# A change to a kernel

A Trainium2 kernel in Tile. Each change is traced through the code before it is run; then its result is given, and at the end why.

## The inputs

From the reference program:

~~~python
D_MODEL = 1024
BATCH = 1
SEQ = 256
DEPTH = 2
HEAD_DIM = 64
HEADS_A = 8
HEADS_B = 8
HEADS_C = 8
WIDTH = HEADS_A * HEAD_DIM
N_BRANCH = 3
ROPE_DIM = HEAD_DIM // 4
ROPE_THETA = 500000.0
MOBA_BLOCK = 256
MOBA_TOPK = 3
MOBA_Q_CHUNK = 32
IDX_HEADS = 8
IDX_DIM = 64
DSA_TOPK_MAX = 256
Q_BLOCK = 128
RMS_EPS = 1e-6
SECTION_SIZES = (
    WIDTH, WIDTH, WIDTH, WIDTH,
    WIDTH, WIDTH, WIDTH, WIDTH,
    WIDTH, WIDTH, WIDTH, WIDTH,
    IDX_HEADS * IDX_DIM, IDX_DIM, IDX_HEADS,
    HEADS_C,
    N_BRANCH * D_MODEL,
)
D_IN = sum(SECTION_SIZES)
SPLIT_POINTS = tuple(int(v) for v in np.cumsum(SECTION_SIZES)[:-1])
GRID_W = 64
CTX_LEN = 256
N_FOURIER_GROUPS = 4
FOURIER_GROUP_DIM = D_MODEL // 8
FOURIER_WIDTH = N_FOURIER_GROUPS * FOURIER_GROUP_DIM
N_SGU_HEADS = 4
SGU_HEAD_DIM = D_MODEL // 8
SGU_WIDTH = N_SGU_HEADS * SGU_HEAD_DIM
CHUNK = 128
EVEN_IN_WIDTH = FOURIER_WIDTH + 2 * SGU_WIDTH
EVEN_OUT_WIDTH = FOURIER_WIDTH + SGU_WIDTH
NA_HEADS = 16
def setup_inputs(seed=0):
    out = dict(first_inputs(seed))
    for name, value in second_inputs(seed + 1).items():
        if name != "x":
            out[name + "_2"] = value
    return out
def setup_inputs(seed=0):
    import zlib
    import numpy as np
    out = dict(_drawn_inputs(seed))
    spreads = {}
    factors = {'norm_gain': 3.842,
     'even_b_s_2': 3.418,
     'odd_q_g_2': 8.0,
     'odd_k_g_2': 8.0,
     'odd_rpb_2': 38.052,
     'ffn_conv_b_2': 8.0}
    for name, (base, spread) in spreads.items():
        noise = np.random.default_rng([zlib.crc32(name.encode()), seed]).standard_normal(out[name].shape)
        drawn = base * np.exp(spread * noise) if base else spread * noise
        out[name] = __import__('jax').numpy.asarray(drawn.astype(out[name].dtype))
    for name, factor in factors.items():
        out[name] = (out[name] * factor).astype(out[name].dtype)
    return out
~~~

## The kernel

This version passes the check below.

~~~python
from contextlib import ExitStack
import numpy as np
import concourse.bass as bass
import concourse.tile as tile
from concourse import mybir
from concourse._compat import with_exitstack
F32 = mybir.dt.float32
F32R = mybir.dt.float32r
I32 = mybir.dt.int32
AF = mybir.ActivationFunctionType
ALU = mybir.AluOpType
AX = mybir.AxisListType
PSUM = bass.MemoryType.PSUM
P = 128
D = 1024
S = 256
KD = D // P
NEG = -1e30
BIG = 3.0e38
FF = 2816
NF = FF // P
NH = NF // 2
EPS = 1e-6
_C = {}
_CN = 0
def _col(name, n):
    global _CN
    _C[name] = (_CN, n)
    _CN += n
for _n, _w in (
    ("ident", 128), ("cos", 32), ("sin", 32), ("m0", 128), ("m1", 256), ("tri", 128), ("ones", 128),
    ("win", 64), ("chan", 256), ("tokc", 512), ("toks", 512),
):
    _col(_n, _w)
_C1 = _C["chan"][0]
def shape_constants():
    c = {n: np.zeros((P, w), np.float64) for n, (_, w) in _C.items()}
    p = np.arange(P)
    c["ident"][:] = np.eye(P)
    inv = np.power(np.float32(500000.0), -np.arange(0, 16, 2, dtype=np.float32) / np.float32(16))
    ang = (np.arange(S, dtype=np.float32)[:, None] * inv[None, :]).astype(np.float32).astype(np.float64)
    for t in range(2):
        a = ang[t * P:(t + 1) * P]
        c["cos"][:, t * 16:t * 16 + 16] = np.concatenate([np.cos(a), np.cos(a)], 1)
        c["sin"][:, t * 16:t * 16 + 16] = np.concatenate([-np.sin(a), np.sin(a)], 1)
    c["m0"][:] = np.where(p[None, :] <= p[:, None], 0.0, NEG)
    c["m1"][:] = np.where(np.arange(S)[None, :] <= p[:, None] + P, 0.0, NEG)
    c["tri"][:] = (p[:, None] <= p[None, :]).astype(np.float64)
    c["ones"][:] = 1.0
    qc = p % 64
    start = np.clip(qc - 8, 0, 48)[:, None]
    kc = np.arange(64)[None, :]
    c["win"][:] = np.where((kc >= start) & (kc < start + 16), 0.0, NEG)
    w = 2 * np.pi * np.outer(p, p) / P
    c["chan"][:, :P] = np.cos(w)
    c["chan"][:, P:] = np.sin(w)
    tt = np.arange(S)
    w = 2 * np.pi * np.outer(tt, tt) / S
    o = 1.0 / np.sqrt(S * P)
    for t in range(2):
        c["tokc"][:, t * S:(t + 1) * S] = np.cos(w[t * P:(t + 1) * P]) * o
        c["toks"][:, t * S:(t + 1) * S] = -np.sin(w[t * P:(t + 1) * P]) * o
    return np.concatenate([c[n] for n in _C], 1).astype(np.float32)
_V = {}
_VN = 0
for _n, _w in (
    ("ng0", 8), ("ng1", 8), ("n1g0", 8), ("n1g1", 8), ("n2g0", 8), ("n2g1", 8),
    ("c", 16), ("qg", 1), ("kg", 1),
    ("cw00", 22), ("cw01", 22), ("cw02", 22), ("cb0", 22),
    ("cw10", 22), ("cw11", 22), ("cw12", 22), ("cb1", 22),
):
    _V[_n] = (_VN, _w)
    _VN += _w
@with_exitstack
def tile_model(ctx: ExitStack, tc: tile.TileContext, A: dict, out: bass.AP, dbg=None):
    nc = tc.nc
    PE, ACT, DVE, POOL, SP = nc.tensor, nc.scalar, nc.vector, nc.gpsimd, nc.sync
    cp = ctx.enter_context(tc.tile_pool(name="cp", bufs=1))
    wp = ctx.enter_context(tc.tile_pool(name="wp", bufs=1))
    sp = ctx.enter_context(tc.tile_pool(name="sp", bufs=1))
    dp = ctx.enter_context(tc.tile_pool(name="dp", bufs=1, space=bass.MemoryType.DRAM))
    pm = ctx.enter_context(tc.tile_pool(name="pm", bufs=1, space=PSUM))
    px = ctx.enter_context(tc.tile_pool(name="px", bufs=1, space=PSUM))
    turn = [None]
    def ps_mm(name):
        if turn[0] is not None:
            turn[0] += 1
            if turn[0] % 4 == 0:
                return px.tile([P, 512], F32, tag="x", bufs=1, name=name)
        return pm.tile([P, 512], F32, tag="mm", bufs=3, name=name)
    def ps_at(name):
        return pm.tile([P, 512], F32, tag="at", bufs=2, name=name)
    def ps_tr(name):
        return pm.tile([P, 512], F32, tag="tr", bufs=2, name=name)
    cst = cp.tile([P, _C1], F32, name="cst")
    vec = cp.tile([P, _VN], F32, name="vec")
    x_sb = cp.tile([P, 2, D], F32, name="x_sb")
    SP.dma_start(x_sb, A["x"].rearrange("(t p) d -> p t d", p=P))
    SP.dma_start(vec, A["vec"])
    SP.dma_start(cst, A["cst"][:, :_C1])
    def C(name, a=0, b=None):
        o, w = _C[name]
        return cst[:, o + a:o + (w if b is None else b)]
    def C2(t, name, a=0, b=None):
        o, w = _C[name]
        return t[:, o - _C1 + a:o - _C1 + (w if b is None else b)]
    def V(name, a=0, b=None):
        o, w = _V[name]
        return vec[:, o + a:o + (w if b is None else b)]
    ident = C("ident")
    uid = [0]
    def nm(s):
        uid[0] += 1
        return f"{s}{uid[0]}"
    def piece(src):
        _, nk, cn = src.shape
        raw = wp.tile([P, nk, cn], F32, tag="raw", bufs=3, name=nm("raw"))
        SP.dma_start(raw, src)
        hi = wp.tile([P, nk, cn], F32R, tag="whi", bufs=5, name=nm("whi"))
        lo = wp.tile([P, nk, cn], F32R, tag="wlo", bufs=5, name=nm("wlo"))
        ACT.activation(hi, raw, AF.Copy)
        DVE.tensor_sub(lo, raw, hi.bitcast(F32))
        return hi, lo, nk
    filler = [None]
    def fill(n=1):
        for _ in range(n):
            if filler[0] is not None and next(filler[0], 0) == 0:
                filler[0] = None
    def chunk(src, step=2):
        kt = src.shape[1]
        return [piece(src[:, k:min(k + step, kt), :]) for k in range(0, kt, step)]
    def mm_tok(ps, pieces, xh, xl, tsl):
        kt = sum(n for _, _, n in pieces)
        k = 0
        for hi, lo, nk in pieces:
            for i in range(nk):
                PE.matmul(ps, xh[:, k, tsl], hi[:, i, :], start=k == 0, stop=False)
                PE.matmul(ps, xh[:, k, tsl], lo[:, i, :], start=False, stop=False)
                PE.matmul(ps, xl[:, k, tsl], hi[:, i, :], start=False, stop=k == kt - 1)
                k += 1
    def mm_feat(ps, pieces, m, xh, xl):
        kt = sum(n for _, _, n in pieces)
        k = 0
        msl = slice(m * P, (m + 1) * P)
        for hi, lo, nk in pieces:
            for i in range(nk):
                PE.matmul(ps, hi[:, i, msl], xh[:, k, :], start=k == 0, stop=False)
                PE.matmul(ps, hi[:, i, msl], xl[:, k, :], start=False, stop=False)
                PE.matmul(ps, lo[:, i, msl], xh[:, k, :], start=False, stop=k == kt - 1)
                k += 1
    def rsqrt(v, n):
        i = sp.tile([P, n], I32, tag="rni", bufs=2, name=nm("rsi"))
        y = sp.tile([P, n], F32, tag="rny", bufs=4, name=nm("rsy"))
        t = sp.tile([P, n], F32, tag="rnt", bufs=2, name=nm("rst"))
        DVE.tensor_scalar(i, v.bitcast(I32), 1, None, op0=ALU.arith_shift_right)
        DVE.tensor_scalar(y.bitcast(I32), i, -1.0, float(0x5F3759DF), op0=ALU.mult, op1=ALU.add)
        for _ in range(3):
            DVE.tensor_mul(t, y, y)
            DVE.scalar_tensor_tensor(t, t, -0.5, v, op0=ALU.mult, op1=ALU.mult)
            DVE.scalar_tensor_tensor(y, t, 1.5, y, op0=ALU.add, op1=ALU.mult)
        return y
    class Row:
        def __init__(self, ap):
            self.ap = ap
            self.ss = None
        def square(self, n):
            if n == 0:
                self.ss = sp.tile([P, 2], F32, tag="rss", bufs=8, name=nm("rss"))
                self.u = sp.tile([P, 1], F32, tag="rsu", bufs=8, name=nm("rsu"))
            junk = sp.tile([P, 512], F32, tag="t512", bufs=4, name=nm("junk"))
            ACT.activation(junk, self.ap[:, n * 512:n * 512 + 512], AF.Square, accum_out=self.ss[:, n:n + 1])
            if n == 0:
                DVE.tensor_scalar(self.u, self.ss[:, 0:1], 1.0 / D, EPS, op0=ALU.mult, op1=ALU.add)
        def rstd(self):
            v = sp.tile([P, 1], F32, tag="rsv", bufs=4, name=nm("rsv"))
            w = sp.tile([P, 1], F32, tag="rsw", bufs=4, name=nm("rsw"))
            i = sp.tile([P, 1], I32, tag="rsi", bufs=4, name=nm("rsi"))
            y = sp.tile([P, 1], F32, tag="rsy", bufs=4, name=nm("rsy"))
            t = sp.tile([P, 1], F32, tag="rst", bufs=4, name=nm("rst"))
            DVE.scalar_tensor_tensor(v, self.ss[:, 1:2], 1.0 / D, self.u, op0=ALU.mult, op1=ALU.add)
            DVE.tensor_scalar(i, v.bitcast(I32), 1, None, op0=ALU.arith_shift_right)
            DVE.tensor_scalar(y.bitcast(I32), i, -1.0, float(0x5F3759DF), op0=ALU.mult, op1=ALU.add)
            DVE.tensor_scalar_mul(w, v, -0.5)
            for _ in range(3):
                DVE.scalar_tensor_tensor(t, y, w, y, op0=ALU.mult, op1=ALU.mult)
                DVE.scalar_tensor_tensor(y, t, 1.5, y, op0=ALU.add, op1=ALU.mult)
            return y
        def norm_T(self, gains, shifts, hh, hl, o):
            y = self.rstd()
            xs = sp.tile([P, D], F32, tag="big", bufs=2, name=nm("xs"))
            DVE.tensor_scalar_mul(xs, self.ap, y)
            for g in range(2):
                ps = ps_tr(nm("pT"))
                f = sp.tile([P, 4, P], F32, tag="t512", bufs=4, name=nm("hf"))
                for i in range(4):
                    k = 4 * g + i
                    PE.transpose(ps[:, i * P:(i + 1) * P], xs[:, k * P:(k + 1) * P], ident)
                for i in range(4):
                    k = 4 * g + i
                    if shifts is None:
                        ACT.activation(f[:, i, :], ps[:, i * P:(i + 1) * P], AF.Copy, scale=gains[:, k:k + 1])
                    else:
                        ACT.activation(f[:, i, :], ps[:, i * P:(i + 1) * P], AF.Identity, scale=gains[:, k:k + 1],
                                       bias=shifts[:, k:k + 1])
                hd = hh[:, 4 * g:4 * g + 4, o:o + P]
                DVE.tensor_copy(hd, f)
                DVE.tensor_sub(hl[:, 4 * g:4 * g + 4, o:o + P], f, hd.bitcast(F32))
    def split_to(hi, lo, src):
        ACT.activation(hi, src, AF.Copy)
        DVE.tensor_sub(lo, src, hi.bitcast(F32))
    modd = dp.tile([2, 2, 6 * D], F32, name="modd")
    def ada(layer, pool, cs):
        for g in range(6):
            s0 = g * 1024
            bias = pool.tile([P, 256], F32, tag="adab", bufs=1, name=nm("adab"))
            for j in range(4):
                SP.dma_start(bias[32 * j:32 * j + 2, :],
                             A["ada_b"][layer:layer + 1, s0 + j * 256:s0 + j * 256 + 256].broadcast_to([2, 256]))
            ps = px.tile([P, 512], F32, tag="x", bufs=1, name=nm("pada"))
            for k in range(KD):
                raw = pool.tile([P, 1024], F32, tag="adaw", bufs=2, name=nm("adaw"))
                SP.dma_start(raw, A["ada_w"][layer, g, :, k, :])
                for j in range(4):
                    PE.matmul(ps[32 * j:32 * j + 2, 0:256], cs[:, 2 * k:2 * k + 2], raw[:, j * 256:j * 256 + 256],
                              start=k == 0, stop=k == KD - 1, tile_position=(0, 32 * j))
                if k == KD - 1:
                    row = pool.tile([P, 256], F32, tag="adar", bufs=1, name=nm("adar"))
                    for j in range(4):
                        r = slice(32 * j, 32 * j + 2)
                        DVE.scalar_tensor_tensor(row[r, :], ps[r, 0:256], 0.5, bias[r, :], op0=ALU.mult, op1=ALU.add)
                        SP.dma_start(modd[layer, :, s0 + j * 256:s0 + j * 256 + 256], row[r, :])
                yield 1
    def block1(pa):
        fb = pa.tile([P, 2, 8], F32, name="fb")
        for l in range(2):
            SP.dma_start(fb[:, l, :], A["fbias"][l:l + 1, :].broadcast_to([P, 8]))
        one = pa.tile([P, 1], F32, name="one")
        DVE.memset(one, 1.0)
        cs = pa.tile([P, 16], F32, name="cs")
        ACT.activation(cs, V("c"), AF.Tanh, scale=0.5)
        DVE.scalar_tensor_tensor(cs, cs, 1.0, V("c"), op0=ALU.add, op1=ALU.mult)
        def rope(q3, t):
            h = q3.shape[1]
            tmp = pa.tile([P, 8, 16], F32, tag="rope", bufs=2, name=nm("rope"))[:, :h, :]
            cos = C("cos", t * 16, t * 16 + 16).unsqueeze(1).broadcast_to([P, h, 16])
            sin = C("sin", t * 16, t * 16 + 16).unsqueeze(1).broadcast_to([P, h, 16])
            DVE.tensor_mul(tmp[:, :, 0:8], q3[:, :, 8:16], sin[:, :, 0:8])
            DVE.tensor_mul(tmp[:, :, 8:16], q3[:, :, 0:8], sin[:, :, 8:16])
            DVE.tensor_mul(q3[:, :, 0:16], q3[:, :, 0:16], cos)
            DVE.tensor_add(q3[:, :, 0:16], q3[:, :, 0:16], tmp)
        def layer(l, hT, done):
            W = A["w_in"][l]
            hh, hl = hT
            def tok(t):
                return slice(t * P, (t + 1) * P)
            def heads_T(pieces, kind, scale, dst):
                for t in range(2):
                    ps = ps_mm(nm("pq"))
                    mm_tok(ps, pieces, hh, hl, tok(t))
                    ps2 = None
                    if kind in ("q", "k"):
                        qs = pa.tile([P, 8, 66], F32, tag="qs", bufs=2, name=nm("qs"))
                        ACT.activation(qs[:, :, 0:64], ps.rearrange("p (h d) -> p h d", h=8), AF.Copy, scale=scale)
                        ci = cum[:, t, :].unsqueeze(2)
                        if kind == "q":
                            POOL.memset(qs[:, :, 64:65], 1.0)
                            DVE.tensor_copy(qs[:, :, 65:66], ci)
                        else:
                            DVE.tensor_scalar_mul(qs[:, :, 64:65], ci, -1.0)
                            POOL.memset(qs[:, :, 65:66], 1.0)
                        for g in range(2):
                            ps2 = ps_tr(nm("pqT"))
                            for h in range(4):
                                PE.transpose(ps2[:66, h * P:(h + 1) * P], qs[:, g * 4 + h, :], ident)
                            DVE.tensor_copy(dst[:, g * 4:g * 4 + 4, tok(t)],
                                            ps2[:66, :].rearrange("p (h t) -> p h t", h=4))
                    else:
                        qs = pa.tile([P, 512], F32, tag="qs", bufs=2, name=nm("qs"))
                        ACT.activation(qs, ps, AF.Copy, scale=scale)
                        rope(qs.rearrange("p (h d) -> p h d", h=8), t)
                        ps2 = ps_tr(nm("pqT"))
                        for h in range(4):
                            PE.transpose(ps2[:, h * P:(h + 1) * P], qs[:, h * P:(h + 1) * P], ident)
                        DVE.tensor_copy(dst[:, :, tok(t)], ps2.rearrange("p (h t) -> p h t", h=4))
                fill()
            def values(pieces):
                v = pa.tile([P, 2, 512], F32, tag="v", bufs=2, name=nm("v"))
                for t in range(2):
                    ps = ps_mm(nm("pv"))
                    mm_tok(ps, pieces, hh, hl, tok(t))
                    ACT.activation(v[:, t, :], ps, AF.Copy)
                fill()
                return v
            def gates(pieces):
                g = pa.tile([P, 4, S], F32, tag="g", bufs=2, name=nm("g"))
                for m in range(0, 4, 2):
                    ps = ps_mm(nm("pg"))
                    mm_feat(ps[:, :S], pieces, m, hh, hl)
                    mm_feat(ps[:, S:], pieces, m + 1, hh, hl)
                    th = sp.tile([P, 512], F32, tag="t512", bufs=4, name=nm("th"))
                    ACT.activation(th, ps, AF.Tanh, scale=0.5)
                    DVE.scalar_tensor_tensor(g[:, m:m + 2, :].rearrange("p a t -> p (a t)"), th, 1.0, ps,
                                             op0=ALU.add, op1=ALU.mult)
                fill()
                return g
            def attend(qT, kT, v, g, mask0, mask1, oh, ol):
                wide = len(qT.shape) == 3 and qT.shape[1] == 8
                for hp in range(4):
                    mx = pa.tile([P, 4], F32, tag="mx", bufs=3, name=nm("mx"))
                    sm_ = pa.tile([P, 4], F32, tag="sum", bufs=3, name=nm("sum"))
                    pr = []
                    for j in range(2):
                        h = 2 * hp + j
                        if wide:
                            q_, k_ = qT[:, h, :], kT[:, h, :]
                        else:
                            q_, k_ = qT[64 * j:64 * j + 64, hp, :], kT[64 * j:64 * j + 64, hp, :]
                        ps = ps_at(nm("psc"))
                        PE.matmul(ps[:, 0:128], q_[:, 0:128], k_[:, 0:128], start=True, stop=True)
                        PE.matmul(ps[:, 128:384], q_[:, 128:256], k_, start=True, stop=True)
                        s_ = pa.tile([P, 384], F32, tag="s", bufs=3, name=nm("s"))
                        DVE.tensor_tensor_reduce(s_[:, 0:128], ps[:, 0:128], mask0, -1.0, BIG, ALU.add, ALU.min,
                                                 mx[:, 2 * j:2 * j + 1])
                        DVE.tensor_tensor_reduce(s_[:, 128:384], ps[:, 128:384], mask1, -1.0, BIG, ALU.add, ALU.min,
                                                 mx[:, 2 * j + 1:2 * j + 2])
                        for q, sl in ((0, slice(0, 128)), (1, slice(128, 384))):
                            ACT.activation(s_[:, sl], s_[:, sl], AF.Exp, scale=-1.0,
                                           bias=mx[:, 2 * j + q:2 * j + q + 1],
                                           accum_out=sm_[:, 2 * j + q:2 * j + q + 1])
                        pr.append(s_)
                    DVE.reciprocal(sm_, sm_)
                    pT = []
                    for j in range(2):
                        for q, sl in ((0, slice(0, 128)), (1, slice(128, 384))):
                            DVE.tensor_scalar_mul(pr[j][:, sl], pr[j][:, sl], sm_[:, 2 * j + q:2 * j + q + 1])
                        ps = ps_tr(nm("ppT"))
                        for b in range(3):
                            PE.transpose(ps[:, b * P:(b + 1) * P], pr[j][:, b * P:(b + 1) * P], ident)
                        t_ = pa.tile([P, 384], F32, tag="pT", bufs=3, name=nm("pT"))
                        ACT.activation(t_, ps[:, :384], AF.Copy)
                        pT.append(t_)
                    po = ps_at(nm("po"))
                    for j in range(2):
                        h = 2 * hp + j
                        PE.matmul(po[64 * j:64 * j + 64, 0:256], v[:, 0, h * 64:h * 64 + 64], pT[j][:, 0:256],
                                  start=True, stop=False)
                    for j in range(2):
                        h = 2 * hp + j
                        PE.matmul(po[64 * j:64 * j + 64, 128:256], v[:, 1, h * 64:h * 64 + 64], pT[j][:, 256:384],
                                  start=False, stop=True)
                    o = pa.tile([P, S], F32, tag="t256", bufs=4, name=nm("o"))
                    DVE.tensor_mul(o, po[:, :S], g[:, hp, :])
                    split_to(oh[:, hp, :], ol[:, hp, :], o)
            qki = pa.tile([P, 8, S], F32, tag="qk", bufs=3, name=nm("qki"))
            qi, ki = qki[:, 0:4, :], qki[:, 4, :]
            heads_T(chunk(W[12]), "rope", 1.0, qi)
            sw = chunk(A["w_sm"][l], 8)
            ps = ps_mm(nm("psm"))
            mm_feat(ps[:, :S], sw, 0, hh, hl)
            smT = pa.tile([P, S], F32, tag="t256", bufs=4, name=nm("smT"))
            ACT.activation(smT, ps[:, :S], AF.Copy)
            sm = pa.tile([P, 2, P], F32, tag="sm", name=nm("sm"))
            ps = ps_tr(nm("psm"))
            for t in range(2):
                PE.transpose(ps[:, tok(t)], smT[:, tok(t)], ident)
            DVE.tensor_copy(sm, ps[:, :S])
            wi = pa.tile([P, 2, 8], F32, tag="wi", name=nm("wi"))
            DVE.tensor_scalar_mul(wi, sm[:, :, 64:72], float(np.float32(8 ** -0.5 * 64 ** -0.5)))
            z = pa.tile([P, 2, 8], F32, tag="z", name=nm("z"))
            lf = pa.tile([P, 2, 8], F32, tag="lf", name=nm("lf"))
            az = pa.tile([P, 2, 8], F32, tag="az", name=nm("az"))
            DVE.tensor_tensor(z, sm[:, :, 72:80], fb[:, l, :].unsqueeze(1).broadcast_to([P, 2, 8]), op=ALU.add)
            DVE.tensor_scalar_min(lf, z, 0.0)
            DVE.scalar_tensor_tensor(az, lf, -2.0, z, op0=ALU.mult, op1=ALU.add)
            ACT.activation(az, az, AF.Exp, scale=-1.0)
            ACT.activation(az, az, AF.Ln, bias=one)
            DVE.tensor_sub(lf, lf, az)
            cum = pa.tile([P, 2, 8], F32, tag="cum", name=nm("cum"))
            ps = ps_tr(nm("pcum"))
            PE.matmul(ps[:, 0:8], C("tri"), lf[:, 0, :], start=True, stop=True)
            PE.matmul(ps[:, 8:16], C("ones"), lf[:, 0, :], start=True, stop=False)
            PE.matmul(ps[:, 8:16], C("tri"), lf[:, 1, :], start=False, stop=True)
            DVE.tensor_copy(cum, ps[:, 0:16])
            ps = ps_tr(nm("pki"))
            for t in range(2):
                rope(sm[:, t:t + 1, 0:16], t)
                dup = pa.tile([P, P], F32, tag="dup", bufs=2, name=nm("dup"))
                DVE.tensor_copy(dup[:, 0:64], sm[:, t, 0:64])
                DVE.tensor_copy(dup[:, 64:128], sm[:, t, 0:64])
                PE.transpose(ps[:, tok(t)], dup, ident)
            DVE.tensor_copy(ki, ps[:, :S])
            sel = []
            for t in range(2):
                n = (t + 1) * P
                cm = C("m0") if t == 0 else C("m1")
                acc = pa.tile([P, n], F32, tag=f"acc{t}", name=nm("acc"))
                DVE.memset(acc, 0.0)
                for h in range(8):
                    hs = slice(64 * (h % 2), 64 * (h % 2) + 64)
                    ps = ps_at(nm("pix"))[:, :n]
                    PE.matmul(ps, qi[hs, h // 2, tok(t)], ki[hs, :n], start=True, stop=True)
                    r = pa.tile([P, S], F32, tag="t256", bufs=4, name=nm("r"))[:, :n]
                    ACT.activation(r, ps, AF.Relu)
                    DVE.scalar_tensor_tensor(acc, r, wi[:, t, h:h + 1], acc, op0=ALU.mult, op1=ALU.add)
                DVE.tensor_add(acc, acc, cm)
                cur = acc
                for r in range(8):
                    m8 = pa.tile([P, 8], F32, tag="m8", bufs=2, name=nm("m8"))
                    DVE.max(m8, cur)
                    nxt = pa.tile([P, S], F32, tag="wk", bufs=2, name=nm("wk"))[:, :n]
                    DVE.match_replace(nxt, m8, cur, -BIG)
                    cur = nxt
                sl = pa.tile([P, n], F32, tag=f"sel{t}", name=nm("sel"))
                DVE.tensor_tensor(sl, cur, acc, op=ALU.is_equal)
                DVE.scalar_tensor_tensor(sl, sl, NEG, cm, op0=ALU.mult, op1=ALU.min)
                sel.append(sl)
            outs = []
            mh = ml = None
            for b in range(3):
                if b < 2:
                    qk = pa.tile([P, 8, S], F32, tag="qk", bufs=3, name=nm("qk"))
                    qT, kT = qk[:, 0:4, :], qk[:, 4:8, :]
                    heads_T(chunk(W[4 * b]), "rope", 0.125, qT)
                    heads_T(chunk(W[4 * b + 1]), "rope", 1.0, kT)
                else:
                    qT = pa.tile([P, 8, S], F32, tag="qk", bufs=3, name=nm("qT"))[:66]
                    kT = pa.tile([P, 8, S], F32, tag="qk", bufs=3, name=nm("kT"))[:66]
                    heads_T(chunk(W[4 * b]), "q", 0.125, qT)
                    heads_T(chunk(W[4 * b + 1]), "k", 1.0, kT)
                v = values(chunk(W[4 * b + 2]))
                g = gates(chunk(W[4 * b + 3]))
                oh = pa.tile([P, 4, S], F32R, tag="oh", bufs=2, name=nm("oh"))
                ol = pa.tile([P, 4, S], F32R, tag="ol", bufs=2, name=nm("ol"))
                m0, m1 = (sel[0], sel[1]) if b == 1 else (C("m0"), C("m1"))
                attend(qT, kT, v, g, m0, m1, oh, ol)
                outs.append((oh, ol))
                if dbg is not None and l == 0:
                    for hp in range(4):
                        o = pa.tile([P, S], F32, tag="t256", bufs=4, name=nm("dbgo"))
                        DVE.tensor_add(o, oh[:, hp, :].bitcast(F32), ol[:, hp, :].bitcast(F32))
                        SP.dma_start(dbg["o"][b, hp], o)
                if b == 0:
                    mac = pa.tile([P, KD, S], F32, tag="mac", name=nm("mac"))
                merge_from = {0: [], 1: [0], 2: [1, 2]}[b]
                for n in merge_from:
                    if n == 2:
                        mh = pa.tile([P, KD, S], F32R, tag="qk", bufs=3, name=nm("mh"))
                        ml = pa.tile([P, KD, S], F32R, tag="qk", bufs=3, name=nm("ml"))
                    for c2 in range(2):
                        pcs = chunk(W[13 + 2 * n + c2])
                        ths = []
                        for m in range(0, 4, 2):
                            ps = ps_mm(nm("pmg"))
                            mm_feat(ps[:, :S], pcs, m, hh, hl)
                            mm_feat(ps[:, S:], pcs, m + 1, hh, hl)
                            th = pa.tile([P, 512], F32, tag="mth", bufs=3, name=nm("mth"))
                            ACT.activation(th, ps, AF.Tanh, scale=0.5)
                            ths.append(th)
                        fill()
                        pcs = chunk(A["w_branch"][l, n, c2])
                        for m in range(0, 4, 2):
                            k = c2 * 4 + m
                            ps = ps_mm(nm("py"))
                            mm_feat(ps[:, :S], pcs, m, outs[n][0], outs[n][1])
                            mm_feat(ps[:, S:], pcs, m + 1, outs[n][0], outs[n][1])
                            th = ths[m // 2]
                            mk = mac[:, k:k + 2, :].rearrange("p a t -> p (a t)")
                            if n == 0:
                                DVE.scalar_tensor_tensor(mk, th, 1.0, ps, op0=ALU.add, op1=ALU.mult)
                            else:
                                DVE.scalar_tensor_tensor(th, th, 1.0, ps, op0=ALU.add, op1=ALU.mult)
                                DVE.tensor_add(mk, mk, th)
                            if n == 2:
                                split_to(mh[:, k:k + 2, :].rearrange("p a t -> p (a t)"),
                                         ml[:, k:k + 2, :].rearrange("p a t -> p (a t)"), mk)
                        fill()
            for c2 in range(2):
                pcs = chunk(A["w_out"][l, c2])
                for t in range(2):
                    ps = ps_mm(nm("pw"))
                    mm_tok(ps, pcs, mh, ml, tok(t))
                    xs = xr[t].ap[:, c2 * 512:c2 * 512 + 512]
                    DVE.scalar_tensor_tensor(xs, ps, 0.25, xs, op0=ALU.mult, op1=ALU.add)
                    xr[t].square(c2)
                    if c2 == 1:
                        done(t)
                fill()
        def h_tiles():
            return (pa.tile([P, KD, S], F32R, tag="hh", name=nm("hh")), pa.tile([P, KD, S], F32R, tag="hl", name=nm("hl")))
        def steps():
            yield from ada(0, pa, cs)
            yield from ada(1, pa, cs)
        filler[0] = steps()
        hT = h_tiles()
        for t in range(2):
            for n in range(2):
                xr[t].square(n)
            xr[t].norm_T(V("ng0"), None, hT[0], hT[1], t * P)
        fill(2)
        nxt = []
        def done0(t):
            if not nxt:
                nxt.append(h_tiles())
            xr[t].norm_T(V("ng1"), None, nxt[0][0], nxt[0][1], t * P)
        def done1(t):
            y = xr[t].rstd()
            for n in range(2):
                xs = xr[t].ap[:, n * 512:n * 512 + 512]
                DVE.scalar_tensor_tensor(xs, xs, y, fg[:, n * 512:n * 512 + 512], op0=ALU.mult, op1=ALU.mult)
                xr[t].square(n)
        layer(0, hT, done0)
        fill(4)
        fg = pa.tile([P, D], F32, name="fg")
        SP.dma_start(fg, A["final_gain"][0:1, :].broadcast_to([P, D]))
        layer(1, nxt[0], done1)
        fill(1000)
    xr = [Row(x_sb[:, t, :]) for t in range(2)]
    with tc.tile_pool(name="pa", bufs=1, reuse_waits="tile") as pa:
        block1(pa)
    turn[0] = 0
    if dbg is not None:
        SP.dma_start(dbg["x1"].rearrange("(t p) d -> p t d", p=P), x_sb)
    b2 = ctx.enter_context(tc.tile_pool(name="b2", bufs=1, reuse_waits="tile"))
    c_sb = b2.tile([P, 2, D], F32, name="c_sb")
    SP.dma_start(c_sb, A["ctx"].rearrange("(t p) d -> p t d", p=P))
    mod = b2.tile([P, 2, 2, 48], F32, name="mod")
    def load_mod(l):
        for s in range(2):
            SP.dma_start(mod[:, l, s, :], modd[l, s].rearrange("(k p) -> p k", p=P), allow_slow_non_contiguous=True)
    def load_gates(pool, l, i, ss):
        o = (2 + 3 * i) * D
        gb = pool.tile([P, len(ss), D], F32, name=nm("gb"))
        for s in ss:
            SP.dma_start(gb[:, s, :], modd[l, s:s + 1, o:o + D].broadcast_to([P, D]))
        return gb
    def gain(l, s, i, g):
        t = b2.tile([P, 8], F32, name=nm("gain"))
        DVE.scalar_tensor_tensor(t, mod[:, l, s, 24 * i + 8:24 * i + 16], 1.0, g, op0=ALU.add, op1=ALU.mult)
        return t, mod[:, l, s, 24 * i:24 * i + 8]
    rows = [Row(c_sb[:, 0, :]), Row(c_sb[:, 1, :]), xr[0], xr[1]]
    def residual(ps, t, n, gb, half, done=None):
        gs = gb[:, 0 if t >= 2 else 1, n * 512:n * 512 + 512]
        r = rows[t].ap[:, n * 512:n * 512 + 512]
        tmp = sp.tile([P, 512], F32, tag="t512", bufs=4, name=nm("res"))
        DVE.scalar_tensor_tensor(tmp, ps, half, gs, op0=ALU.mult, op1=ALU.mult)
        DVE.tensor_add(r, r, tmp)
        if done is not None:
            rows[t].square(n)
            if n == 1:
                done(t)
    gains = {}
    class Normed:
        def __init__(self, l, i, g):
            self.key, self.g, self.hh = (l, i), g, None
        def __call__(self, t):
            if self.hh is None:
                self.hh = b2.tile([P, KD, 512], F32R, tag="hh", name=nm("hh"))
                self.hl = b2.tile([P, KD, 512], F32R, tag="hl", name=nm("hl"))
            l, i = self.key
            s = 0 if t >= 2 else 1
            if (l, i, s) not in gains:
                gains[l, i, s] = gain(l, s, i, V(self.g))
            ga, sh = gains[l, i, s]
            rows[t].norm_T(ga, sh, self.hh, self.hl, t * P)
    def even(pb, hn, done):
        T = 512
        gb = load_gates(pb, 0, 0, (0, 1))
        hh, hl = hn.hh, hn.hl
        W = A["even_in"]
        dft = pb.tile([P, _CN - _C1], F32, name="dft")
        SP.dma_start(dft, A["cst"][:, _C1:])
        bs = pb.tile([P, 4, P], F32, name="bs")
        SP.dma_start(bs, A["even_bs"][0:1, :].broadcast_to([P, 512]).rearrange("p (g q) -> p g q", g=4))
        ws = pb.tile([P, 4, P], F32, name="ws")
        SP.dma_start(ws, A["even_ws"])
        def gelu2(dst, ps, n):
            sq = sp.tile([P, 512], F32, tag="t512", bufs=4, name=nm("gq"))[:, :n]
            ACT.activation(sq, ps, AF.Square)
            DVE.tensor_scalar(sq, sq, 0.044715, 1.0, op0=ALU.mult, op1=ALU.add)
            DVE.tensor_mul(sq, sq, ps)
            ACT.activation(sq, sq, AF.Tanh, scale=float(np.sqrt(2 / np.pi)))
            DVE.scalar_tensor_tensor(dst, sq, 1.0, ps, op0=ALU.add, op1=ALU.mult)
        vn = pb.tile([P, 4, 512], F32, name="vn")
        pcs = chunk(W[2])
        for t in range(4):
            ps = ps_mm(nm("pev"))
            mm_tok(ps, pcs, hh, hl, slice(t * P, t * P + P))
            gelu2(vn[:, t, :], ps, 512)
            sq = sp.tile([P, 512], F32, tag="t512", bufs=4, name=nm("vq"))
            ACT.activation(sq, vn[:, t, :], AF.Square)
            ss = sp.tile([P, 4], F32, tag="vss", bufs=2, name=nm("vss"))
            DVE.tensor_reduce(ss, sq.rearrange("p (g c) -> p g c", g=4), AX.X, ALU.add)
            DVE.tensor_scalar(ss, ss, 1.0 / P, 4 * EPS, op0=ALU.mult, op1=ALU.add)
            y = rsqrt(ss, 4)
            v3 = vn[:, t, :].rearrange("p (g c) -> p g c", g=4)
            DVE.tensor_mul(v3, v3, y.unsqueeze(2).broadcast_to([P, 4, P]))
        fT = pb.tile([P, 4, T], F32, name="fT")
        pcs = chunk(W[0])
        for m in range(4):
            ps = ps_mm(nm("pef"))
            mm_feat(ps, pcs, m, hh, hl)
            ACT.activation(fT[:, m, :], ps, AF.Copy)
        uT = pb.tile([P, 4, T], F32, name="uT")
        pcs = chunk(W[1])
        for m in range(4):
            ps = ps_mm(nm("peu"))
            mm_feat(ps, pcs, m, hh, hl)
            gelu2(uT[:, m, :], ps, T)
        ah = pb.tile([P, KD, T], F32R, name="ah")
        al = pb.tile([P, KD, T], F32R, name="al")
        for s in range(2):
            for g in range(4):
                ab = pb.tile([P, 2, 256], F32, tag="ab", bufs=2, name=nm("ab"))
                ps = ps_tr(nm("pab"))
                for t in range(2):
                    PE.matmul(ps[:, t * 256:t * 256 + 256], fT[:, g, (2 * s + t) * P:(2 * s + t + 1) * P], C2(dft, "chan"),
                              start=True, stop=True)
                ACT.activation(ab, ps, AF.Copy)
                pa_ = ps_at(nm("pfa"))[:, :S]
                for t in range(2):
                    PE.matmul(pa_, ab[:, t, 0:128], C2(dft, "tokc", t * S, t * S + S), start=t == 0, stop=False)
                    PE.matmul(pa_, ab[:, t, 128:256], C2(dft, "toks", t * S, t * S + S), start=False, stop=t == 1)
                sl = slice(s * S, s * S + S)
                ACT.activation(ah[:, g, sl], pa_, AF.Copy)
                DVE.tensor_sub(al[:, g, sl], pa_, ah[:, g, sl].bitcast(F32))
        for t in range(4):
            sl = slice(t * P, t * P + P)
            ps = ps_tr(nm("psg"))
            for g in range(4):
                PE.matmul(ps[:, g * P:g * P + P], vn[:, t, g * P:g * P + P], ws[:, g, :], start=True, stop=True)
            b_ = sp.tile([P, 4, P], F32, tag="t512", bufs=4, name=nm("sg"))
            DVE.tensor_add(b_, ps.rearrange("p (g q) -> p g q", g=4), bs)
            DVE.scalar_tensor_tensor(b_, b_, 0.5, uT[:, :, sl], op0=ALU.mult, op1=ALU.mult)
            split_to(ah[:, 4:8, sl], al[:, 4:8, sl], b_)
        for n in range(2):
            pcs = chunk(A["even_out"][n])
            for t in range(4):
                ps = ps_mm(nm("peo"))
                mm_tok(ps, pcs, ah, al, slice(t * P, t * P + P))
                residual(ps, t, n, gb, 1.0, done)
    def ffn(l, pf, ss, hn, done):
        seg = len(ss)
        T = S * seg
        base = 0 if seg == 2 else S
        toks = range(4) if seg == 2 else (2, 3)
        gb = load_gates(pf, l, 1, (0, 1) if seg == 2 else (0,))
        hh, hl = hn.hh[:, :, base:], hn.hl[:, :, base:]
        up, down = A["ffn_up"][l], A["ffn_down"][l]
        def seg3(t):
            return t.rearrange("p (s t) -> p s t", s=seg)
        for half in range(2):
            gh = pf.tile([P, NH, T], F32R, tag="gh", name=nm("gh"))
            gl = pf.tile([P, NH, T], F32R, tag="gl", name=nm("gl"))
            pcs = None
            for i in range(NH):
                m = half * NH + i
                if m % 2 == 0 or pcs is None:
                    pcs = chunk(up[m // 2])
                pg = ps_mm(nm("pfg"))[:, :T]
                mm_feat(pg, pcs, m % 2, hh, hl)
                pv = ps_mm(nm("pfv"))[:, :T]
                mm_feat(pv, pcs, 2 + m % 2, hh, hl)
                g = sp.tile([P, 512], F32, tag="t512", bufs=4, name=nm("fg"))[:, :T]
                th = sp.tile([P, 512], F32, tag="t512", bufs=4, name=nm("ft"))[:, :T]
                ACT.activation(g, pg, AF.Identity, scale=V(f"cw{l}1", m, m + 1), bias=V(f"cb{l}", m, m + 1))
                g3, p3 = seg3(g), seg3(pg)
                DVE.scalar_tensor_tensor(g3[:, :, 1:S], p3[:, :, 0:S - 1], V(f"cw{l}0", m, m + 1), g3[:, :, 1:S],
                                         op0=ALU.mult, op1=ALU.add)
                DVE.scalar_tensor_tensor(g3[:, :, 0:S - 1], p3[:, :, 1:S], V(f"cw{l}2", m, m + 1), g3[:, :, 0:S - 1],
                                         op0=ALU.mult, op1=ALU.add)
                ACT.activation(th, g, AF.Tanh, scale=0.5)
                DVE.scalar_tensor_tensor(g, th, 1.0, g, op0=ALU.add, op1=ALU.mult)
                DVE.tensor_mul(g, g, pv)
                split_to(gh[:, i, :], gl[:, i, :], g)
            for n in range(2):
                acc = {t: ps_mm(nm("pfd")) for t in toks}
                def step(t, k, hi, lo, i):
                    tsl = slice(t * P - base, t * P - base + P)
                    PE.matmul(acc[t], gh[:, k, tsl], hi[:, i, :], start=k == 0, stop=False)
                    PE.matmul(acc[t], gh[:, k, tsl], lo[:, i, :], start=False, stop=False)
                    PE.matmul(acc[t], gl[:, k, tsl], hi[:, i, :], start=False, stop=k == NH - 1)
                k, last = 0, []
                for hi, lo, nk in chunk_iter(down[half, n]):
                    for i in range(nk):
                        if k >= 4:
                            last.append((k, hi, lo, i))
                        else:
                            for t in toks:
                                step(t, k, hi, lo, i)
                        k += 1
                for t in toks:
                    for a in last:
                        step(t, *a)
                    residual(acc[t], t, n, gb, 0.5, done if half == 1 else None)
    def chunk_iter(src, step=2):
        kt = src.shape[1]
        for k in range(0, kt, step):
            yield piece(src[:, k:min(k + step, kt), :])
    def odd(po, hn, done):
        T = 512
        gb = load_gates(po, 1, 0, (0,))
        hh, hl = hn.hh, hn.hl
        W = A["odd_qkv"]
        qg = po.tile([P, 1], F32, name="qg")
        DVE.tensor_scalar_mul(qg, V("qg"), 0.125)
        qT = po.tile([P, 8, S], F32, name="oqT")
        kT = po.tile([P, 8, T], F32, name="okT")
        v = po.tile([P, 4, D], F32, name="ov")
        oh = po.tile([P, 8, S], F32R, name="ooh")
        ol = po.tile([P, 8, S], F32R, name="ool")
        bias = po.tile([P, 3, 512], F32, name="obias")
        POOL.memset(bias, 0.0)
        win = C("win").unsqueeze(1).broadcast_to([P, 4, 64])
        rp = A["rpb"]
        def qk(ci, toks, g, dst, o):
            pcs = chunk(W[ci])
            c2 = ci % 2
            for t in toks:
                ps = ps_mm(nm("poq"))
                mm_tok(ps, pcs, hh, hl, slice(t * P, t * P + P))
                sq = sp.tile([P, 512], F32, tag="t512", bufs=4, name=nm("oq"))
                ACT.activation(sq, ps, AF.Square)
                ss = sp.tile([P, 8], F32, tag="oss", bufs=2, name=nm("oss"))
                DVE.tensor_reduce(ss, sq.rearrange("p (h d) -> p h d", h=8), AX.X, ALU.add)
                DVE.tensor_scalar(ss, ss, 1.0 / 64, EPS, op0=ALU.mult, op1=ALU.add)
                y = rsqrt(ss, 8)
                DVE.tensor_mul(sq.rearrange("p (h d) -> p h d", h=8), ps.rearrange("p (h d) -> p h d", h=8),
                               y.unsqueeze(2).broadcast_to([P, 8, 64]))
                p2 = ps_tr(nm("poT"))
                for h in range(4):
                    PE.transpose(p2[:, h * P:(h + 1) * P], sq[:, h * P:(h + 1) * P], ident)
                ACT.activation(dst[:, c2 * 4:c2 * 4 + 4, t * P - o:t * P - o + P],
                               p2.rearrange("p (h t) -> p h t", h=4), AF.Copy, scale=g)
        def vals(ci):
            pcs = chunk(W[ci])
            c2 = ci % 2
            for t in range(4):
                ps = ps_mm(nm("pov"))
                mm_tok(ps, pcs, hh, hl, slice(t * P, t * P + P))
                ACT.activation(v[:, t, c2 * 512:c2 * 512 + 512], ps, AF.Copy)
        nb = [0]
        def attend(hp):
            pT = []
            for j in range(2):
                h = 2 * hp + j
                t_ = po.tile([P, 4, S], F32, tag="opT", bufs=2, name=nm("opT"))
                pT.append(t_)
                for q in range(2):
                    ps = ps_at(nm("pos"))
                    PE.matmul(ps, qT[64 * j:64 * j + 64, hp, q * P:q * P + P], kT[64 * j:64 * j + 64, hp, :],
                              start=True, stop=True)
                    rb = po.tile([P, 160], F32, tag="orb", bufs=3, name=nm("orb"))
                    for r in range(2):
                        off = h * 465 + 464 - (10 - 2 * q - r) * 31 - 78
                        SP.dma_start(rb[64 * r:64 * r + 64, 0:157], bass.AP(rp.tensor, off, [[1, 64], [1, 157]]))
                    b_ = bias[:, nb[0] % 3, :]
                    nb[0] += 1
                    POOL.tensor_tensor(b_[:, 256:512].rearrange("p (i c) -> p i c", i=4),
                                       bass.AP(rb.tensor, rb.offset + 156, [list(rb.ap[0]), [-31, 4], [-1, 64]]), win, op=ALU.add)
                    s_ = po.tile([P, 512], F32, tag="os", bufs=3, name=nm("os"))
                    mx = po.tile([P, 2], F32, tag="omx", bufs=4, name=nm("omx"))
                    DVE.tensor_tensor_reduce(s_, ps, b_, -1.0, BIG, ALU.add, ALU.min, mx[:, 0:1])
                    ACT.activation(s_, s_, AF.Exp, scale=-1.0, bias=mx[:, 0:1], accum_out=mx[:, 1:2])
                    DVE.reciprocal(mx[:, 1:2], mx[:, 1:2])
                    DVE.tensor_scalar_mul(s_, s_, mx[:, 1:2])
                    p2 = ps_tr(nm("popT"))
                    for b in range(4):
                        PE.transpose(p2[:, b * P:(b + 1) * P], s_[:, b * P:(b + 1) * P], ident)
                    ACT.activation(t_[:, :, q * P:q * P + P], p2.rearrange("p (b t) -> p b t", b=4), AF.Copy)
            pp = ps_at(nm("poo"))
            for b in range(4):
                for j in range(2):
                    h = 2 * hp + j
                    PE.matmul(pp[64 * j:64 * j + 64, 0:S], v[:, b, h * 64:h * 64 + 64], pT[j][:, b, :],
                              start=b == 0, stop=b == 3)
            ACT.activation(oh[:, hp, :], pp[:, :S], AF.Copy)
            DVE.tensor_sub(ol[:, hp, :], pp[:, :S], oh[:, hp, :].bitcast(F32))
        for c2 in range(2):
            qk(2 + c2, range(4), V("kg"), kT, 0)
            qk(c2, (2, 3), qg, qT, S)
            vals(4 + c2)
            for hp in range(4):
                attend(4 * c2 + hp)
        for n in range(2):
            pcs = chunk(A["odd_o"][n])
            for t in (2, 3):
                ps = ps_mm(nm("poo"))
                mm_tok(ps, pcs, oh, ol, slice(t * P - S, t * P - S + P))
                residual(ps, t, n, gb, 1.0, done)
    for l in range(2):
        load_mod(l)
    def dump(n):
        if dbg is not None:
            SP.dma_start(dbg["x" + n].rearrange("(t p) d -> p t d", p=P), x_sb)
            if "c" + n in dbg:
                SP.dma_start(dbg["c" + n].rearrange("(t p) d -> p t d", p=P), c_sb)
    def store(t):
        SP.dma_start(out[(t - 2) * P:(t - 1) * P, :], rows[t].ap)
    h0 = Normed(0, 0, "n1g0")
    for t in range(4):
        if t < 2:
            for n in range(2):
                rows[t].square(n)
        h0(t)
    h1 = Normed(0, 1, "n2g0")
    with tc.tile_pool(name="pb", bufs=1, reuse_waits="tile") as pb:
        even(pb, h0, h1)
    dump("2")
    h2 = Normed(1, 0, "n1g1")
    with tc.tile_pool(name="pf", bufs=1, reuse_waits="tile") as pf:
        ffn(0, pf, (1, 0), h1, h2)
    dump("3")
    h3 = Normed(1, 1, "n2g1")
    with tc.tile_pool(name="po", bufs=1, reuse_waits="tile") as po:
        odd(po, h2, h3)
    dump("4")
    with tc.tile_pool(name="pg", bufs=1, reuse_waits="tile") as pg:
        ffn(1, pg, (0,), h3, store)
def _tiles(w, cn=512):
    k, n = w.shape
    return w.reshape(k // P, P, n // cn, cn).transpose(2, 1, 0, 3)
def _columns(v):
    return v.reshape(-1, P).T
def lay_out(i):
    i = {n: np.asarray(a) for n, a in i.items()}
    o = {"x": i["x"][0], "ctx": i["ctx_2"][0], "fbias": i["forget_bias"], "final_gain": i["final_gain"][None]}
    w = i["w_in"]
    o["w_in"] = np.stack([np.concatenate([_tiles(w[l][:, :6656]), _tiles(w[l][:, 6736:])]) for l in range(2)])
    sm = np.zeros((2, D, P), np.float32)
    sm[:, :, :80] = w[:, :, 6656:6736]
    o["w_sm"] = np.stack([_tiles(sm[l], P)[0] for l in range(2)])
    o["w_branch"] = np.stack([np.stack([_tiles(i["w_branch"][l, n]) for n in range(3)]) for l in range(2)])
    o["w_out"] = np.stack([_tiles(i["w_out"][l]) for l in range(2)])
    o["ada_w"] = i["ada_w_2"].reshape(2, KD, P, 6, 1024).transpose(0, 3, 2, 1, 4)
    o["ada_b"] = i["ada_b_2"]
    o["even_in"] = _tiles(i["even_w_in_2"][0])
    o["even_out"] = _tiles(i["even_w_out_2"][0])
    o["even_ws"] = i["even_w_s_2"][0].transpose(2, 0, 1)
    o["even_bs"] = i["even_b_s_2"].reshape(1, 512)
    o["odd_qkv"] = _tiles(i["odd_w_qkv_2"][0])
    o["odd_o"] = _tiles(i["odd_w_o_2"][0])
    o["rpb"] = i["odd_rpb_2"][0, :, ::-1, ::-1].reshape(16, 465)
    up = i["ffn_w_up_2"].reshape(2, KD, P, 2, NH, 256)
    o["ffn_up"] = up.transpose(0, 4, 2, 1, 3, 5).reshape(2, NH, P, KD, 512)
    dn = i["ffn_w_down_2"].reshape(2, 2, NH, P, 2, 512)
    o["ffn_down"] = dn.transpose(0, 1, 4, 3, 2, 5)
    v = np.concatenate(
        [_columns(i["norm_gain"][0]), _columns(i["norm_gain"][1]),
         _columns(i["norm1_g_2"][0]), _columns(i["norm1_g_2"][1]),
         _columns(i["norm2_g_2"][0]), _columns(i["norm2_g_2"][1]),
         np.stack([_columns(i["c_2"][0]), _columns(i["c_ctx_2"])], 2).reshape(P, 16),
         np.tile(i["odd_q_g_2"][0], 2)[:, None], np.tile(i["odd_k_g_2"][0], 2)[:, None]]
        + [_columns(a) for l in range(2)
           for a in (*i["ffn_conv_w_2"][l], i["ffn_conv_b_2"][l])], 1)
    o["vec"] = v
    o["cst"] = shape_constants()
    return {n: np.ascontiguousarray(a) for n, a in o.items()}
def kernel(**inputs):
    import concourse.bacc as _bacc
    from concourse.bass_utils import run_bass_kernel_spmd as _run
    nc = _bacc.Bacc("TRN2", target_bir_lowering=False, num_devices=1)
    arrays, aps = {}, {}
    for name, a in lay_out(inputs).items():
        arrays[f"in_{name}"] = a
        aps[name] = nc.dram_tensor(f"in_{name}", a.shape, mybir.dt.from_np(a.dtype), kind="ExternalInput").ap()
    out = nc.dram_tensor("out", (S, D), F32, kind="ExternalOutput").ap()
    with tile.TileContext(nc) as tc:
        tile_model(tc, aps, out)
    r = _run(nc, [arrays], core_ids=[0])
    return r.results[0]["out"].reshape(1, S, D)
~~~

## The check

Each version is built for the chip and then run in the instruction-level simulator with its race detector on. The run must end, and the outputs must be finite and agree with the reference within bounds. A version can fail by a data race, a semaphore race, a deadlock, NaN or inf, wrong values, a read of memory that it has not written, or a refusal by the build. The simulator fills memory that was never written with NaN and refuses most reads of bytes that still belong to an earlier tile. Tile gives a tile its slot at its first write; tiles of one tag take their slots in the order in which the code first writes them, while other ready work may be reordered; a deadlock over slots is found when the kernel is built. The race detector takes semaphore waits and drains, with what follows from them, as order. Queue order serves between TensorE's matmuls and transposes, except in the row-tile case below; on another engine it does not order a compute instruction's write after an earlier compute instruction's read, whatever the distance. It also counts as data races, when nothing orders them, two engines on one PSUM bank and 32-partition quadrant, reads included; two matmuls from different row tiles of one tiling mode into one bank and quadrant; and two Pool instructions in which different Q7 cores both read or both write the same 16 partitions, the cores being counted from each operand's start partition. A wait on an engine's compute instruction covers its earlier compute instructions. Most reads of SBUF or PSUM bytes last written under another tensor's name are refused, padding included.

## Change 1, to the kernel above

~~~diff
--- before.py
+++ after.py
@@ -88,6 +88,8 @@
             if turn[0] % 4 == 0:
                 return px.tile([P, 512], F32, tag="x", bufs=1, name=name)
         return pm.tile([P, 512], F32, tag="mm", bufs=3, name=name)
+    def ps_x(name):
+        return px.tile([P, 512], F32, tag="x", bufs=1, name=name)
     def ps_at(name):
         return pm.tile([P, 512], F32, tag="at", bufs=2, name=name)
     def ps_tr(name):
@@ -107,6 +109,7 @@
     def V(name, a=0, b=None):
         o, w = _V[name]
         return vec[:, o + a:o + (w if b is None else b)]
+    cs = cp.tile([P, 16], F32, name="cs")
     ident = C("ident")
     uid = [0]
     def nm(s):
@@ -209,14 +212,14 @@
         ACT.activation(hi, src, AF.Copy)
         DVE.tensor_sub(lo, src, hi.bitcast(F32))
     modd = dp.tile([2, 2, 6 * D], F32, name="modd")
-    def ada(layer, pool, cs):
+    def ada(layer, pool, bank):
         for g in range(6):
             s0 = g * 1024
             bias = pool.tile([P, 256], F32, tag="adab", bufs=1, name=nm("adab"))
             for j in range(4):
                 SP.dma_start(bias[32 * j:32 * j + 2, :],
                              A["ada_b"][layer:layer + 1, s0 + j * 256:s0 + j * 256 + 256].broadcast_to([2, 256]))
-            ps = px.tile([P, 512], F32, tag="x", bufs=1, name=nm("pada"))
+            ps = bank(nm("pada"))
             for k in range(KD):
                 raw = pool.tile([P, 1024], F32, tag="adaw", bufs=2, name=nm("adaw"))
                 SP.dma_start(raw, A["ada_w"][layer, g, :, k, :])
@@ -236,7 +239,6 @@
             SP.dma_start(fb[:, l, :], A["fbias"][l:l + 1, :].broadcast_to([P, 8]))
         one = pa.tile([P, 1], F32, name="one")
         DVE.memset(one, 1.0)
-        cs = pa.tile([P, 16], F32, name="cs")
         ACT.activation(cs, V("c"), AF.Tanh, scale=0.5)
         DVE.scalar_tensor_tensor(cs, cs, 1.0, V("c"), op0=ALU.add, op1=ALU.mult)
         def rope(q3, t):
@@ -487,10 +489,7 @@
                 fill()
         def h_tiles():
             return (pa.tile([P, KD, S], F32R, tag="hh", name=nm("hh")), pa.tile([P, KD, S], F32R, tag="hl", name=nm("hl")))
-        def steps():
-            yield from ada(0, pa, cs)
-            yield from ada(1, pa, cs)
-        filler[0] = steps()
+        filler[0] = ada(0, pa, ps_x)
         hT = h_tiles()
         for t in range(2):
             for n in range(2):
@@ -646,6 +645,8 @@
         gb = load_gates(pf, l, 1, (0, 1) if seg == 2 else (0,))
         hh, hl = hn.hh[:, :, base:], hn.hl[:, :, base:]
         up, down = A["ffn_up"][l], A["ffn_down"][l]
+        if l == 0:
+            filler[0] = ada(1, pf, ps_at)
         def seg3(t):
             return t.rearrange("p (s t) -> p s t", s=seg)
         for half in range(2):
@@ -672,6 +673,7 @@
                 DVE.scalar_tensor_tensor(g, th, 1.0, g, op0=ALU.add, op1=ALU.mult)
                 DVE.tensor_mul(g, g, pv)
                 split_to(gh[:, i, :], gl[:, i, :], g)
+                fill()
             for n in range(2):
                 acc = {t: ps_mm(nm("pfd")) for t in toks}
                 def step(t, k, hi, lo, i):
@@ -688,10 +690,15 @@
                             for t in toks:
                                 step(t, k, hi, lo, i)
                         k += 1
+                fill(4)
+                if half == 1 and n == 1 and l == 0:
+                    fill(1000)
+                    load_mod(1)
                 for t in toks:
                     for a in last:
                         step(t, *a)
                     residual(acc[t], t, n, gb, 0.5, done if half == 1 else None)
+                fill(4)
     def chunk_iter(src, step=2):
         kt = src.shape[1]
         for k in range(0, kt, step):
@@ -787,8 +794,7 @@
                 ps = ps_mm(nm("poo"))
                 mm_tok(ps, pcs, oh, ol, slice(t * P - S, t * P - S + P))
                 residual(ps, t, n, gb, 1.0, done)
-    for l in range(2):
-        load_mod(l)
+    load_mod(0)
     def dump(n):
         if dbg is not None:
             SP.dma_start(dbg["x" + n].rearrange("(t p) d -> p t d", p=P), x_sb)
~~~

### Trace

1. The diff, hunk by hunk.
- `ps_x`: new helper, PSUM tag "x" in `px`, `bufs=1`.
- `cs` moves to `cp`, [128,16] fp32, 64 bytes a partition.
- `ada` takes `bank` in place of `cs`; `ps = bank(nm("pada"))`.
- The `pa` allocation of `cs` goes; its two writes stay in `block1`.
- In `block1` the filler is `ada(0, pa, ps_x)` only.
- In `ffn` with `l == 0`: `filler[0] = ada(1, pf, ps_at)`. This puts tags "adab", "adaw", "adar" in `pf`, uses PSUM tag "at" (`bufs=2`) and writes `modd[1]`.
- `fill()` closes each iteration `i` of the up-projection loop.
- Down loop: `fill(4)`, then at `half == 1 and n == 1 and l == 0` `fill(1000)` and `load_mod(1)`, and a `fill(4)` after the token loop.
- Only `load_mod(0)` remains before `even`.

2. `cs`. `ACT.activation(cs, V("c"), AF.Tanh, scale=0.5)` and the following DVE line write all 16 columns at the head of `block1`, under the same name that `ada` reads with `cs[:, 2 * k:2 * k + 2]`. Pool `cp` is entered on `ctx` and outlives `pa` and `pf`. No later line writes `cs`, so the reads in `ffn` get the same values as layer 0.

3. Does `ada(0)` finish in `block1`? It yields 6 × 8 = 48 times. The fills are `fill(2)`, then per layer 7 from `heads_T`, 6 from `values` and `gates`, 12 from the merge and 2 from `w_out`, which is 27. The totals run 2, 29, 33 after `fill(4)`, and 48 is passed inside layer 1, where `next(filler[0], 0) == 0` sets the filler to None. All six groups of `modd[0]` are traced before `load_mod(0)` and before `load_gates(pb, 0, 0, ...)`. `turn[0]` is None in `block1`, so "x" has no other user there.

4. `ada(1)` by hand in `ffn(0)`, with `NH` = 11.
- Half 0 up loop: yields 1 to 11. Group 0 closes at 8, group 1 stands at k = 2.
- n = 0: 15, then 19. Group 1 closes at 16.
- n = 1: 23, then 27.
- Half 1 up loop: 38. n = 0: 42, then 46.
- n = 1: `fill(4)` gives 47 and 48, and its third call exhausts the generator. `fill(1000)` is empty.

Group 5's copy-out stands under `if k == KD - 1`, before the `yield`, so its four stores to `modd[1, :, 5120:6144]` are traced before `load_mod(1)`.

5. Who reads layer 1's modulation, and when? `gain(1, s, 0, ...)` is first called from `h2(t)`, reached by `residual(..., done)` only `if n == 1` with `done if half == 1`. That is the token loop directly after `load_mod(1)`; t = 0 takes s = 1 and t = 2 takes s = 0, and `load_mod` fills both. `load_gates(po, 1, 0, ...)` and `load_gates(pg, 1, 1, ...)` come later still. Before this point `gain(0, ...)` reads only `mod[:, 0]`, and `load_gates(pf, 0, 1, ...)` only `modd[0]`. The unwritten half of `mod` is not read early.

6. The DRAM round trip. The Trainium skill, "DMA: Bandwidth & Descriptors", warns that two DMAs on one queue are not ordered and that the reader must wait for the writer's completion. Both are on SP here. `modd` is a pool tile, `dp.tile([2, 2, 6 * D], F32, name="modd")`, and stores and loads both address it through that tile, so Tile draws the read-after-write waits. The reshape to `"(k p) -> p k"` is on the DRAM side. The write to `mod[:, 1, s, :]` is likewise tracked on the tile `mod`.

7. PSUM slots. Could the long-lived `pada` tile close a cycle with the down accumulators? Banks: mm 3, at 2, tr 2, x 1, total 8, unchanged. In `ffn`, `acc` takes four consecutive `ps_mm` tiles, three "mm" and one "x". `ffn` has no other `ps_at` call, and `norm_T` uses "tr". Group g+2 needs the slot of group g, released after its four DVE reads of `ps[r, 0:256]`, traced 8 yields earlier. The last "at" tiles of `even` were read before `ffn`, and the first `pos` tile in `odd` follows group 5's copy-out. No "at" wait depends on a later instruction.

8. Interleaved accumulation. The Trainium skill, "PSUM — Partial Sum Buffer", states that a first matmul clears the written-bits of its bank on the quadrants it writes. The `pada` matmuls with `start=k == 0` land in an "at" bank, partitions 32j to 32j+1, one quadrant each, so the four groups do not clear each other. The open `acc[t]` groups sit in mm and x banks and keep their bits while `fill(4)` runs between k = 3 and the `last` steps. Conversely, `pg` and `pv` starts never touch the "at" bank. `tile_position=(0, 32 * j)` keeps row tile 0 throughout, so no two row tiles meet. The DVE reads of `pada` follow the last matmul through the tile, and ACT does not touch it.

9. SBUF slots and the SP queue. In the down loop `chunk_iter` makes 6 pieces. Pieces 0 and 1 (k 0 to 3) are consumed at once and pieces 2 to 5 are held, 4 of the 5 "whi" slots. `fill` allocates none of these. "adaw" (`bufs=2`): load k+2 waits for the matmuls of k, traced earlier. "adab" (`bufs=1`): the bias for g+1 is loaded after group g's DVE reads. "adar" (`bufs=1`): `row` for g+1 is written after the stores of g. Each wait points backward in trace order, so no cycle forms. Only rows 32j to 32j+1 of `bias`, `ps` and `row` are read, and those rows are written; both DVE inputs start at the same partition.

10. Space while `pf` is open, bytes a partition.
- `cp`: `cst` 896 columns 3584, `vec` 242 columns about 992, `x_sb` 8192, `cs` 64: 12832.
- `wp`: 13 slots × 4096 = 53248.
- `sp`: t512 8192, big 8192, small tags about 1500: about 17900.
- `b2`: `c_sb` 8192, `mod` 768, hh and hl 32768, gains about 200: about 41900.
- `pf`: `gb` 8192, `gh` and `gl` 2 × 11 × 512 × 4 = 45056, new 1024 + 8192 + 1024 = 10240: 63488.

The total is about 189400 bytes, 185 KiB, against about 208 KiB usable by the Trainium skill, "SBUF — State Buffer". For comparison `pb` holds 8192 + 5120 + 4096 + 24576 + 32768 + 4096 = 78848, more than the grown `pf`. `pa` shrinks by one small tile, and `cp` grows by the same.

11. Pool lifetime and the second `ffn`. The generator ends inside `with ... as pf`, so no `pf` tile is made after its close. In `ffn(1)` the filler is None and every `fill` does nothing; `load_mod(1)` is guarded by `l == 0`.

12. Weighing. No fault was found in order, slots, banks or space, and the arithmetic of `ada` is unchanged. The riskiest new access is the read of `mod[:, 1, 1, ...]` in `gain` right behind the DRAM round trip; it is closed by `fill(1000)` and `load_mod(1)` standing before the token loop that calls `done`. The version is expected to pass.

Verdict before the run: it passes the check (chance of passing: 85 in 100).

### Result

The version passed the check.

## Why change 1 passed

A near version read memory that it had not written, or went out of bounds:

~~~text
RuntimeError: Attempt to read data for sbuf tensor mod_7556 (id: 1152) accessed memory that's potentially conflicting with
  - hl729_3805 (line 491, id: 581)
~~~

From that version to this one:

~~~diff
--- before.py
+++ after.py
@@ -692,5 +692,5 @@
                         k += 1
                 fill(4)
-                if half == 1 and n == 1 and filler[0] is not None:
+                if half == 1 and n == 1 and l == 0:
                     fill(1000)
                     load_mod(1)
~~~

The weakest place is the first read of layer 1's half of `mod`. `gain` reads `mod[:, l, s, 24 * i + 8:24 * i + 16]` with `l` = 1 when `residual` calls `done(t)` at `half == 1`, `n == 1` of `ffn(0, ...)`. The only writer of that half is `load_mod(1)`, and the guard `if half == 1 and n == 1 and l == 0:` runs it just before that token loop.

The rule comes from the code. `ada` yields 6 × 8 = 48 times, and `fill` sets `filler[0] = None` on the call after the last yield. Each half gives 11 from the up loop and 4 at each of four `fill(4)` calls, so the count runs 11, 15, 19, 23, 27, 38, 42, 46. The `fill(4)` above the guard takes 47 and 48, and its third call clears the filler. All stores to `modd[1]` are traced by then, and `l == 0` does not depend on the filler.

The near version tested `filler[0] is not None`, which is false at that point, so `load_mod(1)` was never traced. The message refuses a read of `mod_7556` over bytes of `hl729_3805`, whose line 491 is the `return` of `h_tiles`, a tile of the closed pool `pa`. The message does not name the reader; by the code the first read of that half is in `gain`, since the shift is read only together with the scale that `gain` makes. On a chip, scale and shift would be stale bytes (not run).

The trace in hindsight. Steps 4 and 5 decided it. Step 4 counted 46 yields before the last `fill(4)` ahead of the guard and saw its third call exhaust the generator; step 5 placed the first read of layer 1's `mod` directly after `load_mod(1)`. Step 12 named that read as the riskiest, and the near version failed there. Of its two closing lines `load_mod(1)` does the work, since `fill(1000)` is empty at this count.

Step 6 rested on Tile tracking the DRAM tile `modd`, and step 10 on rounded sums for the small tags. The build and the simulator run settle the round trip, the slots and the space for the check only.

To carry over. When a generator's work is spread over `fill` calls and a later load is guarded by a condition, count the yields up to the guard and evaluate the condition there, since an earlier `fill` may already have cleared `filler[0]`. Then confirm that the load is traced before the first read of its destination.
